# A change to a kernel

A Trainium2 kernel in raw Bass. Each change is traced through the code before it is run; then its result is given, and at the end why.

## The inputs

From the reference program:

~~~python
D_MODEL = 1024
BATCH = 1
SEQ = 256
DEPTH = 1
ATT_Q_HEADS = 8
ATT_KV_HEADS = 2
ATT_HEAD_DIM = 64
WINDOW = 128
ATT_BLOCK = 128
GLA_HEADS = 4
GLA_DK = 64
GLA_DV = 128
GLA_GATE_RANK = 16
GLA_GATE_NORMALIZER = 16.0
GLA_CHUNK = 64
N_EXPERTS = 32
TOP_K = 4
D_EXPERT = 1024
SWIGLU_LIMIT = 7.0
SWIGLU_ALPHA = 1.702
MOE_BLOCK = 128
NORM_EPS = 1e-6
ATT_WIDTH = ATT_Q_HEADS * ATT_HEAD_DIM
ATT_KV_WIDTH = ATT_KV_HEADS * ATT_HEAD_DIM
GLA_K_WIDTH = GLA_HEADS * GLA_DK
GLA_V_WIDTH = GLA_HEADS * GLA_DV
MIX_WIDTH = ATT_WIDTH + GLA_V_WIDTH
IN_SPLITS = (ATT_WIDTH, ATT_KV_WIDTH, ATT_KV_WIDTH, GLA_K_WIDTH, GLA_K_WIDTH, GLA_V_WIDTH, GLA_V_WIDTH, GLA_GATE_RANK)
IN_WIDTH = 2 * ATT_WIDTH + 2 * ATT_KV_WIDTH + 2 * GLA_K_WIDTH + 2 * GLA_V_WIDTH + GLA_GATE_RANK - ATT_WIDTH
HEAD_DIM = 64
D_MIX = D_MODEL
RG_WIDTH = 3 * D_MIX // 8
HG_WIDTH = 3 * D_MIX // 8
SC_WIDTH = D_MIX - RG_WIDTH - HG_WIDTH
RG_HEADS = RG_WIDTH // HEAD_DIM
HG_HEADS = HG_WIDTH // HEAD_DIM
def setup_inputs(seed=0):
    out = dict(first_inputs(seed))
    for name, value in second_inputs(seed + 1).items():
        if name != "x":
            out[name + "_2"] = value
    for name, value in third_inputs(seed + 2).items():
        if name != "x":
            out[name + "_3"] = value
    return out
def setup_inputs(seed=0):
    import zlib
    import numpy as np
    out = dict(_drawn_inputs(seed))
    spreads = {}
    factors = {'rg_b_r_2': 8.0, 'rg_b_i_2': 5.813}
    for name, (base, spread) in spreads.items():
        noise = np.random.default_rng([zlib.crc32(name.encode()), seed]).standard_normal(out[name].shape)
        drawn = base * np.exp(spread * noise) if base else spread * noise
        out[name] = __import__('jax').numpy.asarray(drawn.astype(out[name].dtype))
    for name, factor in factors.items():
        out[name] = (out[name] * factor).astype(out[name].dtype)
    return out
~~~

## The kernel

This version passes the check below. Parts that the changes do not touch are left out, as marked.

~~~python
from contextlib import ExitStack
import numpy as np
import concourse.bass as bass
from concourse import mybir
F32 = mybir.dt.float32
F32R = mybir.dt.float32r
I32 = mybir.dt.int32
ALU = mybir.AluOpType
ACT = mybir.ActivationFunctionType
AX = mybir.AxisListType
MUL, ADD, SUB, MAX, MIN = ALU.mult, ALU.add, ALU.subtract, ALU.max, ALU.min
T = 256
# ... lines 13 to 18 left out
NE = 32
# ... lines 20 to 27 left out
EPS = 1e-6
# ... lines 29 to 117 left out
class Plan:
    def __init__(self, nc, ctx, A, out):
# ... lines 120 to 122 left out
        self.ps = [ctx.enter_context(nc.psum_tensor(f"bank{i}", [128, 512], F32)) for i in range(8)]
# ... lines 124 to 134 left out
    def cc(self, name):
        tile, a, n = CONST_COLS[name]
        return self.t[tile][:, a:a + n]
# ... lines 138 to 142 left out
        self.drains, self.held, self.before, self.of = {}, {}, {}, {}
# ... lines 144 to 150 left out
    def up(self, name, *key, frees=None, by=1):
        sem = self.sem(name)
        c = self.counts[name]
        c.n += by
        if key:
            if key in c.value:
                raise ValueError(f"{name} {key} twice")
            c.value[key] = c.n
        if frees is not None:
            self.drains[frees] = (name, c.n)
        return sem, by
    def at(self, name, *key):
        sem = self.sem(name)
        if not key:
            return sem, self.counts[name].n
        known = self.counts[name].known
        return sem, (1 if known is None else known[key])
    def total(self, name):
        return self.sem(name), self.counts[name].total
    def mark(self, name, *key):
        self.sem(name)
        self.counts[name].value[key] = self.counts[name].n
    def mm(self, *key):
        return self.at("mm_done", *key)
    def act(self, *key):
        return self.at("act_done", *key)
    def dve(self, *key):
        return self.at("dve_done", *key)
    def pool(self, *key):
        return self.at("pool_done", *key)
    def MM(self, *key):
        return self.up("mm_done", *key)
    def ACT(self, *key, frees=None):
        return self.up("act_done", *key, frees=frees)
    def DVE(self, *key, frees=None):
        return self.up("dve_done", *key, frees=frees)
    def POOL(self, *key):
        return self.up("pool_done", *key)
    def bank(self, e, *key, hold=False):
        b = self.rotation.pop(0)
        if not hold:
            self.rotation.append(b)
        old, self.held[b] = self.held.get(b), key
        self.of[key] = b
        if old is not None and self.known_drain is not None:
            name, value = self.known_drain[old]
            e.wait_ge(self.sem(name), value)
        return self.ps[b]
    def release(self, *key):
        self.rotation.append(self.of[key])
    def got(self, *key):
        return self.ps[self.of[key]]
# ... lines 203 to 245 left out
def met(k, e, *name, of=("mm_done", "unit_done", "act_done", "dve_done", "pool_done")):
    for flag in of:
        e.wait_ge(*k.at(flag, "meet", *name))
def meet(k, e, own, *name):
    for flag in own:
        k.mark(flag, "meet", *name)
    met(k, e, *name)
PE_, ACT_, DVE_, POOL_ = ("mm_done", "unit_done"), ("act_done",), ("dve_done",), ("pool_done",)
# ... lines 254 to 303 left out
def unit_mm(k, e, bank, u, xhi, xlo, tok=(), parts=None):
# ... lines 305 to 326 left out
def quarters():
    return [(b, h) for b in range(2) for h in range(2)]
def quarter(a, b, h):
    return a[:, b, h * 512:(h + 1) * 512]
# ... lines 331 to 333 left out
        for i, bank in enumerate(banks):
# ... lines 335 to 341 left out
def upper_act(k, e, nm, gain, bias, hi, n=KC, key="hi", frees=False):
    for c in range(n):
# ... lines 344 to 346 left out
        inc = k.ACT(nm, key, c, frees=(nm, "turn", c // 2) if frees else None)
# ... lines 348 to 353 left out
def value_dve(k, e, nm, gain, bias, c, *key):
    x, src = k.t["x"][:, c, :], k.got(nm, "turn", c // 2)[:, c % 2 * 256:(c % 2 + 1) * 256]
    inc = k.DVE(*key, frees=(nm, "turn", c // 2))
# ... lines 357 to 374 left out
    mv = k.t["moments"]
    e.wait_ge(*k.dve(nm, "var", b))
    e.activation(mv[:, b, 1:2], mv[:, b, 1:2], ACT.Sqrt).then_inc(*k.ACT(nm, "std", b))
def square_dve(k, e, nm, b):
    q = k.t["quart"]
    e.wait_ge(*k.act(nm, "sq", b, 1))
    e.wait_ge(*k.dve())
    e.scalar_tensor_tensor(k.t["moments"][:, b, 1:2], q[:, 2 * b:2 * b + 1], EPS, q[:, 2 * b + 1:2 * b + 2], ADD, ADD).then_inc(*k.DVE(nm, "var", b))
def inverse_dve(k, e, nm, b):
    mv = k.t["moments"]
    e.wait_ge(*k.act(nm, "std", b))
    e.reciprocal(mv[:, b, 1:2], mv[:, b, 1:2]).then_inc(*k.DVE(nm, "shift", b))
# ... lines 387 to 389 left out
def rms_squares_act(k, e, nm, each):
    t = k.t
    for b in range(2):
        for h in range(2):
            e.wait_ge(*each(b, h))
            squares_act(k, e, nm, quarter(t["xa"], b, h), b, h, quarter(t["unit"], b, h))
        root_act(k, e, nm, b)
def rms_unit_dve(k, e, nm, b):
    t, mv = k.t, k.t["moments"]
    inverse_dve(k, e, nm, b)
    e.wait_ge(*k.dve())
    for h in range(2):
        e.tensor_scalar(quarter(t["unit"], b, h), quarter(t["xa"], b, h), mv[:, b, 1:2], None, MUL).then_inc(*k.DVE(nm, "unit", b, h))
def rms_dve(k, e, nm, add=None):
# ... lines 404 to 412 left out
def chain_act(k, e, nm, src, done, then):
    e.activation(k.t["warm"], k.cc("ident")[:, 0:1], ACT.Sqrt).then_inc(*k.ACT())
    for b in range(2):
        for h in range(2):
            e.wait_ge(*done(b, h))
            squares_act(k, e, nm, src(b, h), b, h, quarter(k.t["scrap"], b, h))
        root_act(k, e, nm, b)
    k.mark("act_done", "meet", nm)
    rms_squares_act(k, e, then, lambda b, h: k.dve(nm, "x", b, h))
    met(k, e, nm)
def chain_dve(k, e, nm, src, row, then, frees=None):
    t, mv = k.t, k.t["moments"]
    def scaled(b, h):
        if frees:
            e.wait_ge(*k.act(nm, "sq", b, h))
        e.tensor_tensor(quarter(t["unit"], b, h), src(b, h), row[:, h * 512:(h + 1) * 512], MUL).then_inc(*k.DVE(frees=frees and frees(b, h)))
    def add(b):
        inverse_dve(k, e, nm, b)
        e.wait_ge(*k.dve())
        for h in range(2):
            e.scalar_tensor_tensor(quarter(t["xa"], b, h), quarter(t["unit"], b, h), mv[:, b, 1:2], quarter(t["xa"], b, h), MUL, ADD).then_inc(*k.DVE(nm, "x", b, h))
    for h in range(2):
        scaled(0, h)
    if not frees:
        scaled(1, 0)
    square_dve(k, e, nm, 0)
    add(0)
    if frees:
        scaled(1, 0)
    scaled(1, 1)
    square_dve(k, e, nm, 1)
    add(1)
    meet(k, e, DVE_, nm)
    square_dve(k, e, then, 0)
    rms_unit_dve(k, e, then, 0)
    square_dve(k, e, then, 1)
    rms_unit_dve(k, e, then, 1)
# ... lines 450 to 482 left out
def acc_free(k, nm):
    for b in range(2):
        for h in range(2):
            k.release(nm, "acc", b, h)
# ... lines 487 to 535 left out
    bank = k.bank(e, nm)
# ... lines 537 to 555 left out
        bank = k.bank(e, nm, c)
# ... lines 557 to 604 left out
    e.tensor_tensor_scan(k.t[f"{nm}P{r}"], k.cc(f"r{r}")[:, 0:n * 256], flat(g), 0.0, MUL, ADD).then_inc(*k.DVE(nm, "sums", r))
# ... lines 606 to 623 left out
        key = (nm, "score", li, c, par)
        out, bank = D[:, par, c:c + w, :, :].rearrange("p c b s -> p (c b) s"), k.got(*key)[:, 0:w * 256].rearrange("p (b s) -> p b s", s=128)
# ... lines 626 to 637 left out
        key = (nm, "score", 8, c, par)
# ... lines 639 to 678 left out
    one = [("b_ada", 6 * DM)] + [(n, DM) for n in ("g_pre_mix", "g_post_mix", "g_pre_ffn", "g_post_ffn")] \
# ... lines 680 to 688 left out
def lay_params(k, g, names, early, ctx):
    rows, where = 0, []
# ... lines 691 to 723 left out
def params_dve(k, e, g):
    PT, PR, _ = k.plist[g]
# ... lines 726 to 774 left out
    bank = k.bank(e, "ada", i)
# ... lines 776 to 783 left out
    row = k.t[f"row{i % 2}"]
    if i in ROW_TILES:
        bank = k.bank(e, "gate", i)
# ... lines 787 to 824 left out
    bank = k.bank(e, "gate", i)
    e.wait_ge(*k.act("ada", i))
    e.matmul(bank[:, :], k.t["pick"], late_row(k, i)).then_inc(*k.MM("flip", i))
def late_gate_pool(k, e):
    g, bias, gain = k.t["g2"], k.t["unit"][:, 1, :], k.t["g1"]
    e.wait_ge(*k.mm("pre2", "turn", 3))
    for out, row in ((bias, k.A["b_ada"][0][5 * DM:6 * DM]), (gain, k.A["g_post_ffn"][0])):
# ... lines 832 to 836 left out
    e.tensor_tensor(g, g, gain, MUL).then_inc(*k.POOL("g2", "done"))
# ... lines 838 to 895 left out
    bank = k.bank(e, "b1T")
# ... lines 897 to 901 left out
    bank = k.bank(e, "late params")
    for g in (1, 2):
        e.wait_ge(*k.total(f"params{g}"))
        for i, rows in enumerate(k.plist[g][1]):
            t = e.transpose(bank[:, (2 * g - 2 + i) * 128:(2 * g - 1 + i) * 128], rows, k.cc("ident"))
    t.then_inc(*k.MM("late params"))
def turned_dve(k, e):
# ... lines 909 to 911 left out
    for g in (1, 2):
        inc = k.DVE("params", g, frees=("late params",) if g == 2 else None)
# ... lines 914 to 920 left out
def in_unit_act(k, e, n):
# ... lines 922 to 925 left out
    bank = k.got("w_in", n)
    inc = k.ACT("in", n, frees=None if g in (2, 7, 8) else ("w_in", n))
# ... lines 928 to 952 left out
def keys_dve(k, e):
    e.wait_ge(*k.act("v"))
    bank = k.got("w_in", 5)
    for half in range(2):
        src = bank[64 - half * 64:128 - half * 64, 0:256]
        inc = k.DVE("keys", frees=("w_in", 5)) if half else k.DVE()
# ... lines 959 to 970 left out
    bank = k.bank(e, "gla", "gate")
# ... lines 972 to 1074 left out
def gla_keep_dve(k, e, l):
    S = k.t["S"]
# ... lines 1077 to 1079 left out
    for c in range(2):
        e.wait_ge(*k.mm("gla", "score", l, c))
        for par in range(2):
            key = ("gla", "score", l, c, par)
            bank, h = k.got(*key), 2 * c + par
            inc = k.DVE("gla", "keep", l, c, par, frees=key)
# ... lines 1086 to 1096 left out
        bank = k.bank(e, "gla", "out", h0)
# ... lines 1098 to 1211 left out
def gate_rows_act(k, e, sem, at, gain):
    for i, row in enumerate((k.A["b_ada"][0][at:at + DM], k.A[gain][0])):
        e.dma_start(k.t["scrap"][:, i, :], row.partition_broadcast(128)).then_inc(*k.up(sem, by=16))
def row_gate_dve(k, e, n, sem, last):
    g, rows = k.t[n], k.t["scrap"]
    e.wait_ge(*k.total(sem))
    e.wait_ge(*k.act("grow", last))
    e.tensor_tensor(g, g, rows[:, 0, :], ADD).then_inc(*k.DVE())
    e.wait_ge(*k.dve())
    e.tensor_tensor(g, g, rows[:, 1, :], MUL).then_inc(*k.DVE(n, "done"))
# ... lines 1222 to 1231 left out
def swa_scores_pe(k, e, x):
# ... lines 1233 to 1238 left out
        g, cc = gs[a // 2], a % 2
# ... lines 1240 to 1243 left out
    for par in range(2):
        e.matmul(banks[par][:, :].rearrange("p (a k) -> p a k", k=nk), t["swaident"], over(t["swamask"][:, 256 - nk:256], w),
                 start=False, stop=True, skip_group_check=True).then_inc(*k.MM("swa", "s", x, par))
# ... lines 1247 to 1256 left out
def swa_exp_act(k, e, x):
# ... lines 1258 to 1261 left out
    for i in range(2 * w):
        par, a = divmod(i, w)
        inc = k.ACT(frees=("swa", "s", x, par)) if a == w - 1 else k.ACT()
        e.activation(t[f"sap{x % 2}"][:, i * nk:(i + 1) * nk], k.got("swa", "s", x, par)[:, a * nk:(a + 1) * nk], ACT.Exp,
                     bias=t[f"smx{x}"][:, i:i + 1], accum_out=t[f"ssm{x}"][:, i:i + 1]).then_inc(*inc)
# ... lines 1267 to 1275 left out
def swa_diag_pool(k, e, x):
    w = 2 * swa_shape(x)[3]
    e.wait_ge(*k.dve("swa", "r", x))
    e.tensor_tensor(k.t[f"sdg{x}"], over(k.cc("ident"), w), along(k.t[f"ssm{x}"][:, 0:w], 128), MUL).then_inc(*k.POOL("swa", "d", x))
# ... lines 1280 to 1283 left out
        bank = k.bank(e, "swa", "t", x, par)
# ... lines 1285 to 1302 left out
    bank = k.bank(e, "swa", "pv", x)
# ... lines 1304 to 1327 left out
    acc = acc_banks(k, e, "w_out")
# ... lines 1329 to 1413 left out
    sb("S", 128, 4, 3, 128), sb("og", 128, 4, 256)
# ... lines 1415 to 1439 left out
GROUPS = [(p, s) for p in range(NE) for s in range(2 if p in WIDE else 1)]
# ... lines 1441 to 1443 left out
OF = [[n for n, (q, _) in enumerate(GROUPS) if q == p] for p in range(NE)]
def route_pe(k, e):
    t = k.t
    bank = k.bank(e, "logits4")
# ... lines 1448 to 1457 left out
    bank = k.bank(e, "logits")
# ... lines 1459 to 1464 left out
    bank, tri, one = k.bank(e, "places"), k.cc("tri"), t["one1"]
# ... lines 1466 to 1485 left out
    t, one = k.t, k.t["one1"]
    perm = t["perm"][0:NE, :]
    if c == 0:
        bank = k.bank(e, "gT")
# ... lines 1490 to 1498 left out
        bank = k.bank(e, "perm")
# ... lines 1500 to 1502 left out
def bias2_pe(k, e):
    t = k.t
    for b, hf in quarters():
        e.matmul(k.bank(e, "b2", b, hf)[:, :], t["gT"][:, b * 128:(b + 1) * 128], t["b2"][:, hf * 512:(hf + 1) * 512]).then_inc(*k.MM("b2", b, hf))
def bias2_dve(k, e):
    e.wait_ge(*k.dve())
    for b, hf in quarters():
        av = quarter(k.t["acc"], b, hf)
        e.wait_ge(*k.mm("b2", b, hf))
        e.tensor_tensor(av, k.got("b2", b, hf)[:, :], av, ADD).then_inc(*k.DVE(frees=("b2", b, hf)))
# ... lines 1513 to 1527 left out
def route_dve(k, e):
    t = k.t
    L, mask, gates, st = t["L"], t["mask2"][:, :, 0:NE], t["gates"], t["st"]
# ... lines 1531 to 1550 left out
    bank = k.got("places")
# ... lines 1552 to 1559 left out
    both = slice(0, 2 * NE)
    e.tensor_copy(t["cnt"], bank[:, 2 * NE:3 * NE]).then_inc(*k.DVE())
    e.scalar_tensor_tensor(t["keys"], bank[both, 2 * NE:3 * NE], 32.0, k.cc("keyrow")[both, :], MUL, ADD).then_inc(*k.DVE())
    e.scalar_tensor_tensor(st[both, 8:9], bank[both, 3 * NE:3 * NE + 1], 32.0, k.cc("keycol")[both, :], MUL, ADD).then_inc(*k.DVE(frees=("places",)))
    e.wait_ge(*k.dve())
    e.tensor_scalar(t["keys"], t["keys"], st[both, 8:9], None, ALU.is_gt).then_inc(*k.DVE())
    e.wait_ge(*k.dve())
    e.tensor_reduce(st[both, 9:10], t["keys"], AX.X, ADD).then_inc(*k.DVE())
    e.wait_ge(*k.dve())
    e.tensor_scalar(t["perm"], k.cc("ranks")[both, :], st[both, 9:10], None, ALU.is_equal).then_inc(*k.DVE("perm"))
# ... lines 1570 to 1572 left out
    e.tensor_reduce(st[:, 2:4], gates, AX.X, ADD).then_inc(*k.DVE())
    e.wait_ge(*k.dve())
    e.reciprocal(st[:, 2:4], st[:, 2:4]).then_inc(*k.DVE())
# ... lines 1576 to 1578 left out
    e.tensor_tensor(gates, gates, along(st[:, 2:4], NE), MUL).then_inc(*k.DVE("gates"))
    one = slice(0, NE)
    e.tensor_tensor(t["keys"][one, :], t["perm"][one, :], k.cc("capof")[one, :], MUL).then_inc(*k.DVE())
    e.wait_ge(*k.dve())
    e.tensor_reduce(st[one, 10:11], t["keys"][one, :], AX.X, ADD).then_inc(*k.DVE())
    e.wait_ge(*k.dve())
    e.tensor_scalar(t["caps"], k.cc("ident")[one, one], st[one, 10:11], None, MUL).then_inc(*k.DVE("caps"))
    e.wait_ge(*k.mm("perm"))
    bank = k.got("perm")[:, :].rearrange("p (i e) -> p i e", i=16)
# ... lines 1588 to 1593 left out
    e.tensor_reduce(st[:, 4:5], t["cnt"], AX.X, MAX).then_inc(*k.DVE())
    e.wait_ge(*k.dve())
    e.tensor_scalar(t["count"], st[:, 4:5], -0.5, 0.0, ADD, MAX).then_inc(*k.DVE("count"))
def mark_dve(k, e, n):
    t, (p, s) = k.t, GROUPS[n]
    if n >= 3:
        e.wait_ge(*k.mm("G", n - 3))
# ... lines 1601 to 1613 left out
    bank = k.bank(e, "xs", n)
# ... lines 1615 to 1627 left out
    bank = k.bank(e, "xg", n)
# ... lines 1629 to 1632 left out
def select_g_pe(k, e, n):
    bank = k.bank(e, "G", n)
# ... lines 1635 to 1637 left out
    m.then_inc(*k.MM("G", n))
# ... lines 1639 to 1648 left out
def select_g_act(k, e, n):
    if n >= 5:
        e.wait_ge(*k.mm("scatter", n - 5))
    e.wait_ge(*k.mm("G", n))
    e.activation(k.t[f"G{n % 5}"], k.got("G", n)[:, 0:256], ACT.Copy).then_inc(*k.ACT("G", n, frees=("G", n)))
# ... lines 1654 to 1657 left out
def up_pe(k, e, p, c, banks):
    t, m = k.t, k.up_load(p, c // 2)
    if c == 0:
        e.wait_ge(*k.act("xg", OF[p][-1]))
# ... lines 1662 to 1676 left out
def bias_pe(k, e, p, banks):
    t = k.t
    for n in OF[p]:
        if SLIM[n]:
            for q in range(4):
                rows = slice(q % 2 * NE, (q % 2 + 1) * NE)
# ... lines 1683 to 1685 left out
        for j in range(2):
            rows = slice(j * NE, (j + 1) * NE)
# ... lines 1688 to 1699 left out
        bank = k.got("up", n, j)
        e.tensor_scalar(t[f"sx{j}"], bank[:, 0:512:2], 7.0, None, MIN).then_inc(*k.DVE("gate", "x", n, j))
        e.tensor_scalar(a[:, j * 256:(j + 1) * 256], bank[:, 1:512:2], 7.0, -7.0, MIN, MAX).then_inc(*k.DVE(frees=("up", n, j)))
# ... lines 1703 to 1710 left out
        before = [m for m in range(n) if UPS[m] > j]
# ... lines 1712 to 1715 left out
def turn_a_pe(k, e, n):
    bank = k.bank(e, "aT", n)
    e.wait_ge(*k.dve("gate", n))
    for c in range(2 if SLIM[n] else 4):
        a = k.t[f"ab{n % 3}"][:, c * 128:(c + 1) * 128] if SLIM[n] else k.t[f"ab{n % 3}"][:, c:512:4]
        i = e.transpose(bank[:, c * 128:(c + 1) * 128], a, k.cc("ident"))
# ... lines 1722 to 1727 left out
def down_pe(k, e, p, half, banks):
    m = k.down_load(p, half)
    if half == 0:
        e.wait_ge(*k.act("aT", OF[p][-1]))
    W = k.expert_slot(m).rearrange("p (r n) -> p r n", r=4)
    e.wait_ge(*k.expert_landed(m))
    for n in OF[p]:
        for r in range(4):
            if SLIM[n]:
                a = k.t[f"aT{n % 3}"][:, half, r * 32:(r + 1) * 32]
                for h in range(4):
                    q = e.matmul(banks[n][h * 32:(h + 1) * 32, 0:256], a, W[:, r, h * 256:(h + 1) * 256], start=half + r == 0, stop=half + r == 4, skip_group_check=True)
                continue
            a = k.t[f"aT{n % 3}"][:, r, half * CAP:(half + 1) * CAP]
            for h in range(2):
                q = e.matmul(banks[n][h * CAP:(h + 1) * CAP, :], a, W[:, r, h * 512:(h + 1) * 512], start=half + r == 0, stop=half + r == 4, skip_group_check=True)
    q.then_inc(*k.up("expert_used"))
def down_act(k, e, n):
# ... lines 1746 to 1748 left out
    e.activation(k.t[f"Y{n % 3}"][:, 0:COLS[n]], k.got("down", n)[:, 0:COLS[n]], ACT.Copy).then_inc(*k.ACT("Y", n, frees=("down", n)))
def scatter_pe(k, e, n):
    t = k.t
    e.wait_ge(*k.act("Y", n))
    if SLIM[n]:
        for q in range(4):
            bank, rows = k.bank(e, "back", n, q), slice(q * 32, (q + 1) * 32)
            for b in range(2):
                i = e.matmul(bank[:, b * 256:(b + 1) * 256], t[f"G{n % 5}"][rows, b * 128:(b + 1) * 128], t[f"Y{n % 3}"][rows, 0:256])
            i.then_inc(*k.MM("back", n, q))
        k.mark("mm_done", "scatter", n)
        return
    for b in range(2):
        for h in range(2):
            bank, half = k.bank(e, "back", n, b, h), slice(h * CAP, (h + 1) * CAP)
            e.matmul(bank[:, :], t[f"G{n % 5}"][half, b * 128:(b + 1) * 128], t[f"Y{n % 3}"][half, :]).then_inc(*k.MM("back", n, b, h))
    k.mark("mm_done", "scatter", n)
def scatter_dve(k, e, n, *key):
    e.wait_ge(*k.dve())
    if SLIM[n]:
        for q in range(4):
# ... lines 1770 to 1778 stand in the diff
            av, bank = k.t["acc"][:, b, h * 512:(h + 1) * 512], k.got("back", n, b, h)[:, :]
            e.wait_ge(*k.mm("back", n, b, h))
            if n == 0:
# ... lines 1782 to 1787 stand in the diff
        if p < NE:
            ups = {n: [k.bank(e, "up", n, j, hold=True) for j in range(UPS[n])] for n in OF[p]}
        for c in range(KC):
            if p < NE:
                up_pe(k, e, p, c, ups)
            if p == 0:
                route_rest_pe(k, e, c)
            if p == LATE_AT and c == 5:
                turned_pe(k, e)
                for i in LATE:
# ... lines 1798 to 1800 left out
            if c == 1 and p >= 1:
                for n in OF[p - 1]:
                    turn_a_pe(k, e, n)
            elif c == 3 and p >= 2:
                for n in OF[p - 2]:
                    scatter_pe(k, e, n)
            elif c == 4 and p + 1 < NE:
                for n in OF[p + 1]:
                    select_x_pe(k, e, n)
                for n in OF[p + 1] + (OF[0] if p == 0 else []):
                    select_g_pe(k, e, n)
            elif c == 6 and p + 1 < NE:
                for n in OF[p + 1]:
                    turn_x_pe(k, e, n)
        if p < NE:
            bias_pe(k, e, p, ups)
# ... lines 1817 to 1822 stand in the diff
        if p < NE:
            for n in OF[p]:
# ... lines 1825 to 1832 stand in the diff
def experts_act(k, e):
    for p in range(NE + 1):
        if p >= 1:
            for n in OF[p - 1]:
                turn_a_act(k, e, n)
        if p + 1 < NE:
            for n in OF[p + 1]:
                select_x_act(k, e, n)
            for n in OF[p + 1] + (OF[0] if p == 0 else []):
                select_g_act(k, e, n)
# ... lines 1843 to 1845 left out
            for n in OF[p + 1]:
                turn_x_act(k, e, n)
        if p < NE:
            for n in OF[p]:
# ... lines 1850 to 1852 left out
        if p >= 1:
            for n in OF[p - 1]:
                down_act(k, e, n)
    k.mark("act_done", "meet", "experts")
    return over_count(k, e)
def experts_dve(k, e):
    e.wait_ge(*k.dve())
    for n in OF[0]:
        mark_dve(k, e, n)
    for p in range(NE + 1):
        if p + 1 < NE:
            for n in OF[p + 1]:
# ... lines 1865 to 1871 stand in the diff
            bias2_dve(k, e)
        if p < NE:
            for n in OF[p]:
# ... lines 1875 to 1881 stand in the diff
    if s < NSLOT // 2:
        for j in range(k.last_load - NSLOT, k.last_load):
            if j % NSLOT // 2 == s:
                _, _, _, flag, key = k.loads[j]
                e.wait_ge(*(k.lo_at(key) if flag == "lo_done" else k.at(flag, *key)))
        return
    halves = [(2 * s - NSLOT + i) % NP for i in range(2)]
    e.wait_ge(*k.used(max(u for u in range(k.last_dense + 1) if u % NP in halves)))
def experts_sp(k, e):
    expert = [0] * NE
# ... lines 1892 to 1917 left out
def overflow_sp(k, e):
# ... lines 1919 to 1921 left out
    e.wait_ge(*k.expert_free(NE * 6 - 1))
    with e.If(e.value_load(t["count"][0:1, 0:1], min_val=0, max_val=T) >= 1):
        for x in range(NE):
            W1, W2 = wview(k.A["w_mlp1"][0, x]), wview(k.A["w_mlp2"][0, x])
            for h in range(4):
                if x or h:
                    e.wait_ge(*(k.at("slow_mm_done", x, "up", h - 1) if h else k.at("slow_mm_done", x - 1, "down", 1)))
                e.dma_start(wt, W1[:, :, h * 512:(h + 1) * 512]).then_inc(*k.up("slow_in", x, "up", h, by=16))
            for hf in range(2):
                e.wait_ge(*(k.at("slow_mm_done", x, "down", 0) if hf else k.at("slow_mm_done", x, "up", 3)))
# ... lines 1932 to 1940 stand in the diff
        met(k, e, "experts")
        for x in range(NE):
            for h in range(4):
                e.wait_ge(*k.at("slow_in", x, "up", h))
                for j in range(2):
                    bank = ps[j]
                    if h:
                        e.wait_ge(*k.at("slow_dve_done", x, h - 1, j))
                    elif x:
                        e.wait_ge(*k.at("slow_dve_done", x - 1, "down", 1, 1))
# ... lines 1951 to 1955 left out
                k.mark("slow_mm_done", x, "up", h)
            e.wait_ge(*k.at("slow_dve_done", x, 3, 1))
            for hf in range(2):
                e.wait_ge(*k.at("slow_in", x, "down", hf))
                for b in range(2):
                    if hf:
                        e.wait_ge(*k.at("slow_dve_done", x, "down", 0, b))
                    for c in range(KC):
                        m = e.matmul(ps[2 + b][:, :], act[:, c, b * 128:(b + 1) * 128], wt[:, c, :], start=c == 0, stop=c == KC - 1)
                    m.then_inc(*k.up("slow_mm_done", x, "down", hf, b))
                k.mark("slow_mm_done", x, "down", hf)
        e.wait_ge(*k.at("slow_dve_done", NE - 1, "down", 1, 1))
def overflow_act(k, e, past):
    t = k.t
    with e.If(past >= 1):
        met(k, e, "experts")
        for x in range(NE):
            for h in range(4):
                for j in range(2):
# ... lines 1975 to 1981 stand in the diff
    with e.If(past >= 1):
        met(k, e, "experts")
        gov = t["gov"]
        e.tensor_tensor(gov, t["posm"], over(t["caprow"], 2), ALU.is_gt).then_inc(*k.up("slow_dve_done"))
        e.wait_ge(*k.at("slow_dve_done"))
        e.tensor_tensor(gov, gov, t["gates"], MUL).then_inc(*k.up("slow_dve_done"))
        e.wait_ge(*k.at("slow_dve_done"))
        e.tensor_scalar(gov, gov, 0.5, None, MUL).then_inc(*k.up("slow_dve_done"))
        for x in range(NE):
            for h in range(4):
                for j in range(2):
                    bank, c, out = ps[j], 4 * h + 2 * j, t["s_act"][:, 2 * h + j, :]
                    e.wait_ge(*k.at("slow_mm_done", x, h, j))
                    if h + j == 0 and x:
                        e.wait_ge(*k.at("slow_mm_done", x - 1, "down", 1))
                    e.wait_ge(*k.at("slow_dve_done"))
                    e.tensor_tensor(t["s_x"], bank[:, 0:256], b1T[:, c:c + 1, x].to_broadcast([128, 256]), ADD).then_inc(*k.up("slow_dve_done"))
                    e.tensor_tensor(out, bank[:, 256:512], b1T[:, c + 1:c + 2, x].to_broadcast([128, 256]), ADD).then_inc(*k.up("slow_dve_done"))
                    e.wait_ge(*k.at("slow_dve_done"))
                    e.tensor_scalar(t["s_x"], t["s_x"], 7.0, None, MIN).then_inc(*k.up("slow_dve_done", x, h, j, "x"))
                    e.tensor_scalar(out, out, 7.0, -7.0, MIN, MAX).then_inc(*k.up("slow_dve_done"))
                    e.wait_ge(*k.at("slow_act_done", x, h, j))
                    e.wait_ge(*k.at("slow_dve_done"))
                    e.scalar_tensor_tensor(t["s_x"], t["s_th"], 1.0, t["s_x"], ADD, MUL).then_inc(*k.up("slow_dve_done"))
                    e.wait_ge(*k.at("slow_dve_done"))
# ... lines 2007 to 2067 stand in the diff
    k.border("overflow")
    k.wide = k.t["expert"][:, NSLOT // 2, :].rearrange("p (k n) -> p k n", k=KC)
    with ExitStack() as ci:
        bi = lambda name, *sh: k.sb(name, sh, F32, ci)
        bi("htok", 128, 2, DM)
        bi("mask2", 128, 2, 2 * NE)
        for n in ("L", "gates", "posm", "gov", "gatp", "posp"):
            bi(n, 128, 2, NE)
        bi("st", 128, 16), bi("gT", NE, 512), bi("cnt", 128, NE), bi("caprow", 128, NE)
        bi("keys", 2 * NE, NE), bi("perm", 2 * NE, NE), bi("caps", NE, NE)
        k.sb("idx", [1, NE], I32, ci)
        for i in range(3):
            bi(f"P{i}", 128, 2, CAP), bi(f"Pg{i}", 128, 2, 128), bi(f"aT{i}", 128, 4, 128)
            bi(f"xg{i}", 128, KC, CAP)
        for i in range(2):
            k.t[f"xs{i}"] = flat(k.t["unit"])[:, i * 512:(i + 1) * 512]
        bi("best", 128, 2, 8), bi("whichf", 128, 2, 8), k.sb("which", [128, 2, 8], mybir.dt.uint32, ci)
        for i in range(5):
            bi(f"G{i}", 128, 256)
        for i in range(2):
            bi(f"sx{i}", 128, 256), bi(f"sh{i}", 128, 256)
        share = bi("share", 128, 3072)
        k.t["parts"] = share[:, 0:256]
# ... lines 2091 to 2099 stand in the diff
MIX_ORDER = (0, 3, 1, 2)
HEADS_A, HEADS_B = (0, 1, 6, 7), (2, 3, 4, 5)
def z_unit_pe(k, e, n):
    t, g = k.t, Z_ORDER[n]
    unit_mm(k, e, k.bank(e, "w_in_2", n), k.first["w_in_2"] + n, t["a2_hi"], t["a2_lo"], [j for j in range(2) if 2 * g + j in Z_TOK])
def z_unit_act(k, e, n):
    u = k.first["w_in_2"] + n
    split_act(k, e, u + 3)
    e.wait_ge(*k.used(u))
    e.activation(flat(pair(k.t["z"], Z_ORDER[n])), k.got("w_in_2", n)[:, :], ACT.Copy).then_inc(*k.ACT("z", n, frees=("w_in_2", n)))
# ... lines 2110 to 2124 left out
def heads2_act(k, e, nm, rt):
    e.wait_ge(*k.mm(nm))
    e.activation(rt, k.got(nm)[:, 0:256], ACT.Sqrt, bias=k.t["hg_sm"][:, 9:10]).then_inc(*k.ACT(nm, "rt", frees=(nm,)))
def rows_half_pe(k, e, acc, u, xhi, xlo, b, first):
# ... lines 2129 to 2133 left out
    for c in range(2):
        for w, x in ((hi, xhi), (hi, xlo), (lo, xhi)):
            for h in range(2):
                m = e.matmul(acc[b, h][:, :], x[:, c, b * 128:(b + 1) * 128], w[:, c, h * 512:(h + 1) * 512], start=fresh, stop=False, skip_group_check=True)
# ... lines 2138 to 2140 left out
def block2_pe(k, e):
    t = k.t
    turn_rows_pe(k, e, "mix2", done=k.dve)
    first_units_pe(k, e, [k.bank(e, "w_in_2", n) for n in range(2)], k.first["w_in_2"], ((), ()), "mix2", t["a2_hi"], t["a2_lo"])
# ... lines 2145 to 2147 left out
    acc, u = acc_banks(k, e, "w_out_2"), k.first["w_out_2"]
# ... lines 2149 to 2155 left out
        bank = k.bank(e, "hg", "out", c)
# ... lines 2157 to 2198 left out
def block2_act(k, e):
# ... lines 2200 to 2215 left out
    e.wait_ge(*k.dve("mix2", "lo", 3))
# ... lines 2217 to 2224 left out
    for c in range(3):
        e.activation(t["u"][:, c, :], t["z"][:, c, :], ACT.Identity, bias=cb[:, c:c + 1], scale=cw[:, 9 + c:10 + c]).then_inc(*k.ACT("rg", "tap", c))
# ... lines 2227 to 2251 left out
def between_act(k, e, li):
# ... lines 2253 to 2264 left out
    if li == 1:
# ... lines 2266 to 2271 left out
        for c in range(3):
            half = sm[:, 21 + c:22 + c]
            e.activation(t["a"][:, c, :], t["r"][:, c, :], ACT.Exp, bias=half, scale=half).then_inc(*k.ACT())
        e.wait_ge(*k.act())
        for c in range(3):
            half = sm[:, 21 + c:22 + c]
            e.activation(t["r"][:, c, :], t["r"][:, c, :], ACT.Tanh, bias=half, scale=half).then_inc(*k.ACT())
        e.activation(t["rb2"], t["a"], ACT.Square).then_inc(*k.ACT("rg", "t"))
    elif li == 2:
        e.wait_ge(*k.dve("rg", "b2"))
        e.activation(t["rb2"], t["rb2"], ACT.Sqrt, scale=-1.0).then_inc(*k.ACT("rg", "beta"))
# ... lines 2283 to 2286 left out
def small2_dve(k, e):
# ... lines 2288 to 2290 left out
    e.memset(sm[:, 9:10], EPS).then_inc(*k.DVE())
# ... lines 2292 to 2405 left out
    nlam, e1, zz, z2, acc = [sm[:, 3 * i:3 * i + 3] for i in range(5)]
# ... lines 2407 to 2430 left out
def add_sums_dve(k, e, nm, done, sums):
    def add(b, h):
        xa = quarter(k.t["xa"], b, h)
        e.wait_ge(*done(b, h))
        e.tensor_tensor(xa, k.got(sums, "acc", b, h)[:, :], xa, ADD).then_inc(*k.DVE(nm, "x", b, h, frees=(sums, "acc", b, h)))
# ... lines 2436 to 2438 left out
    acc = acc_banks(k, e, "ple_proj")
# ... lines 2440 to 2456 left out
    acc = acc_banks(k, e, "ple_gate")
# ... lines 2458 to 2463 left out
def conv_ffn_act(k, e):
# ... lines 2465 to 2468 left out
    for b, h in quarters():
        e.wait_ge(*done(b, h))
        e.activation(quarter(t["pp"], b, h), k.got("ple_proj", "acc", b, h)[:, :], ACT.Copy, scale=0.5).then_inc(*k.ACT("pp", b, h, frees=("ple_proj", "acc", b, h)))
# ... lines 2472 to 2498 left out
    for b, h in quarters():
# ... lines 2500 to 2503 left out
        e.activation(quarter(t["unit"], b, h), k.got("ple_gate", "acc", b, h)[:, :], ACT.Tanh, scale=0.5).then_inc(*k.ACT("ple", "tanh", b, h, frees=("ple_gate", "acc", b, h)))
    k.mark("act_done", "meet", "fin2")
    e.activation(t["warm"], k.cc("ident")[:, 0:1], ACT.Sqrt).then_inc(*k.ACT())
# ... lines 2507 to 2513 left out
def conv_ffn_dve(k, e):
# ... lines 2515 to 2540 left out
    add = add_sums_dve(k, e, "ple", done, "cf")
# ... lines 2542 to 2546 left out
    xa, unit = t["xa"], t["unit"]
    def gated(b, h):
        e.wait_ge(*k.act("ple", "tanh", b, h))
        e.wait_ge(*k.act("pp", b, h))
        e.scalar_tensor_tensor(quarter(unit, b, h), quarter(unit, b, h), 1.0, quarter(t["pp"], b, h), ADD, MUL).then_inc(*k.DVE())
        e.wait_ge(*k.dve())
        e.tensor_tensor(quarter(xa, b, h), quarter(xa, b, h), quarter(unit, b, h), ADD).then_inc(*k.DVE("fin2", "x", b, h))
# ... lines 2554 to 2608 left out
def norm_act(k, e, nm, ln, u):
    t, mv = k.t, k.t["moments"]
    gain, bias = k.V[ln + "_g_3"], k.V[ln + "_b_3"]
    def std(b):
        e.wait_ge(*k.dve(nm, "var", b))
        e.activation(mv[:, b, 1:2], mv[:, b, 1:2], ACT.Sqrt, bias=t["quart"][:, 0:1]).then_inc(*k.ACT(nm, "std", b))
    e.activation(t["warm"], k.cc("ident")[:, 0:1], ACT.Sqrt).then_inc(*k.ACT())
    std(0)
    e.wait_ge(*k.dve(nm, "shift", 0))
    for h in range(2):
        cols = slice(h * 512, (h + 1) * 512)
        e.activation(t["unit"][:, 0, cols], t["xa"][:, 0, cols], ACT.Identity, bias=mv[:, 0, 2:3], scale=mv[:, 0, 1:2]).then_inc(*k.ACT(nm, "unit", 0, h))
# ... lines 2621 to 2623 left out
def sums_dve(k, e, nm, u, scale, b, h):
    t, cols = k.t, slice(h * 512, (h + 1) * 512)
    xa = t["xa"][:, b, cols]
    e.wait_ge(*(k.used(u) if b + h == 2 else k.mm(nm, "acc", b, h)))
    e.scalar_tensor_tensor(xa, k.got(nm, "acc", b, h)[:, :], scale, xa, MUL, ADD).then_inc(*k.DVE(frees=(nm, "acc", b, h)))
    e.wait_ge(*k.dve())
    e.bn_stats(t["stats"][:, b, h, :], xa).then_inc(*k.DVE())
def mean_dve(k, e, nm, b):
    t, mv = k.t, k.t["moments"]
    e.wait_ge(*k.dve())
    e.bn_aggr(mv[:, b, 0:2], t["stats"][:, b, :, :].rearrange("p a b -> p (a b)")).then_inc(*k.DVE(nm, "var", b))
def rstd_dve(k, e, nm, b):
    mv = k.t["moments"]
    e.wait_ge(*k.act(nm, "std", b))
    e.reciprocal(mv[:, b, 1:2], mv[:, b, 1:2]).then_inc(*k.DVE(nm, "rstd", b))
def shift_dve(k, e, nm, b):
    mv = k.t["moments"]
    e.wait_ge(*k.dve())
    e.scalar_tensor_tensor(mv[:, b, 2:3], mv[:, b, 0:1], -1.0, mv[:, b, 1:2], MUL, MUL).then_inc(*k.DVE(nm, "shift", b))
def norm_dve(k, e, nm, ln, u, scale):
    t, mv = k.t, k.t["moments"]
    gain, bias = k.V[ln + "_g_3"], k.V[ln + "_b_3"]
# ... lines 2646 to 2656 left out
    for h in range(2):
        cols = slice(h * 512, (h + 1) * 512)
        e.tensor_scalar(t["unit"][:, 1, cols], t["xa"][:, 1, cols], mv[:, 1, 0:1], mv[:, 1, 1:2], SUB, MUL).then_inc(*k.DVE(nm, "unit", 1, h))
    lower_dve(k, e, nm, gain, bias, t["x_hi"], t["x_lo"])
def last_norm_act(k, e, nm):
    t, mv = k.t, k.t["moments"]
# ... lines 2663 to 2669 left out
def last_norm_pool(k, e, nm):
    t = k.t
    unit, rows = t["unit"][:, 0, 512:], t["rows"]
# ... lines 2673 to 2678 left out
    t, mv = k.t, k.t["moments"]
    def centre(b, h):
        e.scalar_tensor_tensor(quarter(t["unit"], b, h), quarter(t["xa"], b, h), mv[:, b, 0:1], t["rows"][:, 0, h * 512:(h + 1) * 512], SUB, MUL).then_inc(*k.DVE())
    def finish(b, h):
        e.scalar_tensor_tensor(quarter(t["unit"], b, h), quarter(t["unit"], b, h), mv[:, b, 1:2], t["rows"][:, 1, h * 512:(h + 1) * 512], MUL, ADD).then_inc(*k.DVE("out", b, h))
# ... lines 2684 to 2714 left out
    e.tensor_scalar(k.t["rows"], k.t["rows"], ALPHA, None, MUL).then_inc(*k.POOL())
# ... lines 2716 to 2720 left out
        e.tensor_tensor(t["xa"][:, b, :], t["unit"][:, b, :], t["rows"][:, 0, :], MUL).then_inc(*k.POOL())
        e.wait_ge(*k.pool())
        e.tensor_tensor(t["xa"][:, b, :], t["xa"][:, b, :], t["rows"][:, 1, :], ADD).then_inc(*(k.POOL(nm, "x") if b else k.POOL()))
# ... lines 2724 to 2779 left out
    e.tensor_scalar(t["rows"][:, 0, :], t["rows"][:, 0, :], ALPHA, None, MUL).then_inc(*k.POOL())
# ... lines 2781 to 2784 left out
        e.tensor_tensor(t["xa"][:, b, :], t["unit"][:, b, :], t["rows"][:, 0, :], MUL).then_inc(*(k.POOL("l0_ffn1", "x") if b else k.POOL()))
# ... lines 2786 to 2809 left out
        bank = k.bank(e, "gm", "mix", i)
# ... lines 2811 to 2821 left out
    acc = acc_banks(k, e, "gm")
# ... lines 2823 to 2839 left out
    t, mv = k.t, k.t["mv"]
# ... lines 2841 to 2864 left out
        e.activation(v, v, ACT.Identity, bias=mv[:, 0, 2:3], scale=mv[:, 0, 1:2]).then_inc(*k.ACT("gm", "unit", i))
# ... lines 2866 to 2883 left out
    v, mv = t["gv3"], t["mv"]
# ... lines 2885 to 2913 left out
        o, u, bank = t[f"tmp{i % 2}"], t[f"gel{i % 4}"], k.got("gm", "mix", i)
# ... lines 2915 to 2934 left out
def gmlp_pool(k, e):
# ... lines 2936 to 2942 left out
    for ch in range(24):
        for a, n, g in gm_groups(ch):
            e.wait_ge(*k.pool())
            e.tensor_scalar(t["mbias"][a:a + n, ch, :], t["wsum"][a:a + n, g, :], k.V["l0_gm_ln_b_3"][a:a + n, ch:ch + 1], None, MUL).then_inc(*k.POOL())
            e.wait_ge(*k.pool())
            e.tensor_tensor(t["mbias"][a:a + n, ch, :], t["mbias"][a:a + n, ch, :], t["gbs"][a:a + n, g, :], ADD).then_inc(*k.POOL())
# ... lines 2949 to 3003 left out
def nsa_in_act(k, e):
# ... lines 3005 to 3011 left out
        bank = k.got("nsa", g)
# ... lines 3013 to 3032 left out
    e.activation(t["identr"], k.cc("ident"), ACT.Copy).then_inc(*k.ACT())
# ... lines 3034 to 3069 left out
        for hf in range(2):
# ... lines 3071 to 3076 left out
def hidden_pe(k, e, nm):
    t, bank = k.t, k.bank(e, "cmp", nm, "parts")
    e.wait_ge(*k.at("hidden_in", nm))
# ... lines 3080 to 3085 left out
def hidden_part_act(k, e, nm):
# ... lines 3087 to 3091 left out
    for par in range(2):
        rows = slice(64 * par, 64 * par + 60)
        inc = k.ACT("cmp", nm, "parts", frees=("cmp", nm, "parts")) if par else k.ACT()
        e.activation(k.t["hpart"][rows, :], k.got("cmp", nm, "parts")[rows, 0:256], ACT.Copy).then_inc(*inc)
# ... lines 3096 to 3098 left out
        bank = k.bank(e, "cmp", nm, h)
# ... lines 3100 to 3111 left out
    t, bank = k.t, k.bank(e, "cmp", "k", "out")
# ... lines 3113 to 3123 left out
def compressed_k_dve(k, e):
# ... lines 3125 to 3130 left out
    for par in range(2):
        rows = slice(64 * par, 64 * par + 64)
        e.tensor_tensor(t["kbd"][rows, :, par * 15:(par + 1) * 15], t["kcm"][rows, :].rearrange("p (g n) -> p g n", g=4),
                        t["rot"][rows, :].rearrange("p (g n) -> p g n", g=4), ADD).then_inc(*(k.DVE("cmp", "k") if par else k.DVE()))
def compressed_v_pe(k, e):
    t, bank = k.t, k.bank(e, "cmp", "v", "out")
# ... lines 3137 to 3142 left out
    bank = k.got("cmp", "v", "out")[0:60, 0:256].rearrange("p (g d) -> p g d", g=4)
# ... lines 3144 to 3150 left out
    bank = k.bank(e, "short", n)
# ... lines 3152 to 3155 left out
    bank = k.bank(e, "nsa", "gates")
# ... lines 3157 to 3160 left out
def short_dve(k, e, n, step):
    t = k.t
    p, st = t[f"sp{n}"], t[f"sst{n}"]
# ... lines 3164 to 3187 left out
    bank = k.bank(e, "short", "turn", n)
# ... lines 3189 to 3195 left out
def job_scores_pe(k, e, x):
# ... lines 3197 to 3199 left out
    for cc in range(2):
# ... lines 3201 to 3205 left out
    for par in range(2):
        late = banks[par][:, :].rearrange("p (a k) -> p a k", k=nk)[:, :, n * 128:nk]
        e.matmul(late, t["identr"], over(t["maskr"], 512 // nk), start=False, stop=True, skip_group_check=True).then_inc(*k.MM("att", "s", x, par))
# ... lines 3209 to 3215 left out
def job_exp_act(k, e, x):
# ... lines 3217 to 3220 left out
    for par in range(2):
        e.wait_ge(*k.dve("att", "max", x, par))
        for a in range(w):
            i = par * w + a
            e.activation(t[f"ap{x % 3}"][:, i * nk:(i + 1) * nk], k.got("att", "s", x, par)[:, a * nk:(a + 1) * nk], ACT.Exp,
                         bias=t[f"amx{x % 4}"][:, i:i + 1], accum_out=t[f"asm{x % 4}"][:, i:i + 1]) \
# ... lines 3227 to 3243 left out
def job_weight_pool(k, e, x):
    e.wait_ge(*k.dve("att", "r", x))
    p, r = job_weighted(k, x, 1)
    e.tensor_tensor(p, p, r, MUL).then_inc(*k.POOL("att", "w", x, 1))
# ... lines 3248 to 3250 left out
        bank = k.bank(e, "att", "t", x, par)
# ... lines 3252 to 3270 left out
        bank = k.bank(e, "att", "o", n, g, hold=True)
# ... lines 3272 to 3490 left out
    ffn3_dve(k, e, "l0_ffn2")
    norm_dve(k, e, "l0_ffn2", "l0_ln3", last["l0_ffn2"], 0.5)
    ffn3_dve(k, e, "l1_ffn1")
    norm_dve(k, e, "l1_ffn1", "l1_ln1", last["l1_ffn1"], 0.5)
    nsa_in_dve(k, e)
    nsa_dve(k, e)
    ffn3_dve(k, e, "l1_ffn2")
    last_norm_dve(k, e, "l1_ffn2", last["l1_ffn2"], 0.5)
def program_pool(k, e):
    start_pool(k, e)
# ... lines 3501 to 3507 stand in the diff
    decay_less_pool(k, e, "hg", 3)
    for n in ("mix2", "fin2"):
        meet(k, e, POOL_, n)
    first_residual_pool(k, e)
    gmlp_pool(k, e)
    meet(k, e, POOL_, "gm")
    residual_pool(k, e, "l0_ffn2", "gm")
    scaled_rows_pool(k, e, "l0_ln3")
    residual_pool(k, e, "l1_ffn1", "l0_ffn2")
    scaled_rows_pool(k, e, "l1_ln1")
    residual_pool(k, e, "nsa", "l1_ffn1")
    e.wait_ge(*k.dve("l1_ffn1", "lo", 3))
    e.memset(k.t["kbd"], 0.0).then_inc(*k.POOL())
    for par in range(2):
        rows = slice(64 * par, 64 * par + 64)
        e.wait_ge(*k.pool())
        e.tensor_copy(k.t["fold60"][rows, :], k.cc("ident")[rows, 64 * par:64 * par + 60]).then_inc(*k.POOL())
    e.wait_ge(*k.pool())
    e.memset(k.t["hpart"], 0.0).then_inc(*k.POOL("cmp", "zero"))
    meet(k, e, POOL_, "nsa_in")
# ... lines 3528 to 3587 left out
~~~

## The check

Each version is built for the chip and then run in the instruction-level simulator with its race detector on. The run must end, and the outputs must be finite and agree with the reference within bounds. A version can fail by a data race, a semaphore race, a deadlock, NaN or inf, wrong values, a read of memory that it has not written, or a refusal by the build. The simulator fills memory that was never written with NaN and refuses most reads of bytes that still belong to an earlier tile.

## Change 1, to the kernel above

~~~diff
--- before.py
+++ after.py
@@ -1770,9 +1770,6 @@
             av = k.t["acc"][:, :, q * 256:(q + 1) * 256]
             e.wait_ge(*k.mm("back", n, q))
             e.tensor_tensor(av, two(k.got("back", n, q)[:, :]), av, ADD).then_inc(*k.DVE(frees=("back", n, q)))
-            if key and q % 2:
-                for b in range(2):
-                    k.mark("dve_done", *key, b, q // 2)
         return
     for b in range(2):
         for h in range(2):
@@ -1782,6 +1779,24 @@
                 e.tensor_copy(av, bank).then_inc(*k.DVE(frees=("back", n, b, h)))
             else:
                 e.tensor_tensor(av, bank, av, ADD).then_inc(*k.DVE(*((*key, b, h) if key else ()), frees=("back", n, b, h)))
+def sums_begin_pe(k, e):
+    for b, h in quarters():
+        bank = k.bank(e, "sum", "acc", b, h, hold=True)
+        e.wait_ge(*k.dve("acc", b, h))
+        e.matmul(bank[:, :], k.cc("ident"), quarter(k.t["acc"], b, h), start=True, stop=False, skip_group_check=True)
+def sums_end_pe(k, e):
+    t, n = k.t, OF[NE - 1][0]
+    e.wait_ge(*k.act("Y", n))
+    for b, h in quarters():
+        bank = k.got("sum", "acc", b, h)
+        for q in (2 * h, 2 * h + 1):
+            rows = slice(q * 32, (q + 1) * 32)
+            m = e.matmul(bank[:, q % 2 * 256:(q % 2 + 1) * 256], t[f"G{n % 5}"][rows, b * 128:(b + 1) * 128], t[f"Y{n % 3}"][rows, 0:256],
+                         start=False, stop=True, skip_group_check=True)
+        m.then_inc(*k.MM("sum", "acc", b, h))
+    acc_free(k, "sum")
+def sum_bank(k, b, h):
+    return k.got("sum", "acc", b, h)[:, :]
 SMALL_AT = 18
 def experts_pe(k, e):
     for p in range(NE + 1):
@@ -1817,6 +1832,8 @@
         if p >= 1:
             downs = {n: k.bank(e, "down", n, hold=True) for n in OF[p - 1]}
             for i in range(2):
+                if i and p == NE:
+                    sums_begin_pe(k, e)
                 down_pe(k, e, p - 1, i, downs)
             for n in OF[p - 1]:
                 k.release("down", n)
@@ -1825,8 +1842,7 @@
                 for j in range(UPS[n]):
                     k.release("up", n, j)
     past = over_count(k, e)
-    for n in OF[NE - 1]:
-        scatter_pe(k, e, n)
+    sums_end_pe(k, e)
     for flag in PE_:
         k.mark(flag, "meet", "experts")
     return past
@@ -1865,7 +1881,7 @@
                 mark_dve(k, e, n)
         if p >= 2:
             for n in OF[p - 2]:
-                scatter_dve(k, e, n)
+                scatter_dve(k, e, n, *(("acc",) if p == NE else ()))
         if p == LATE_AT:
             turned_dve(k, e)
         if p == B2_AT:
@@ -1875,7 +1891,6 @@
                 gate_dve(k, e, n)
         if p == SMALL_AT:
             small2_dve(k, e)
-    e.memset(k.t["moments"][:, :, 2:3], EPS).then_inc(*k.DVE())
     k.mark("dve_done", "meet", "experts")
     return over_count(k, e)
 def dense_left(k, e, s):
@@ -1932,9 +1947,8 @@
                 e.dma_start(wt, W2[:, :, hf * 512:(hf + 1) * 512]).then_inc(*k.up("slow_in", x, "down", hf, by=16))
         e.wait_ge(*k.at("slow_mm_done", NE - 1, "down", 1))
 def over_banks(k):
-    n = OF[NE - 1][0]
-    back = {k.of["back", n, q] for q in range(4)}
-    return [k.ps[i] for i in range(8) if i not in back]
+    sums = {k.of["sum", "acc", b, h] for b, h in quarters()}
+    return [k.ps[i] for i in range(8) if i not in sums]
 def overflow_pe(k, e, past):
     t, wt, act, ps = k.t, k.wide, k.t["s_act"], over_banks(k)
     with e.If(past >= 1):
@@ -1975,7 +1989,6 @@
                     e.wait_ge(*k.at("slow_dve_done", x, h, j, "x"))
                     e.activation(t["s_th"], t["s_x"], ACT.Tanh, scale=0.851).then_inc(*k.up("slow_act_done", x, h, j))
         e.wait_ge(*k.at("slow_dve_done", NE - 1, "down", 1, 1))
-    met(k, e, "experts", of=PE_)
     k.past("act", "overflow")
 def overflow_dve(k, e, past):
     t, b1T, ps = k.t, k.t["b1T"], over_banks(k)
@@ -2007,61 +2020,21 @@
                     e.scalar_tensor_tensor(out, out, 1.0, t["s_x"], ADD, MUL).then_inc(*k.up("slow_dve_done", x, h, j))
             for hf in range(2):
                 for b in range(2):
-                    av = t["acc"][:, b, hf * 512:(hf + 1) * 512]
+                    av = sum_bank(k, b, hf)
                     e.wait_ge(*k.at("slow_mm_done", x, "down", hf, b))
-                    e.scalar_tensor_tensor(av, ps[2 + b][:, :], t["gov"][:, b, x:x + 1], av, MUL, ADD).then_inc(*k.up("slow_dve_done", x, "down", hf, b))
+                    e.wait_ge(*k.at("slow_dve_done"))
+                    e.tensor_scalar(t["s_out"], ps[2 + b][:, :], t["gov"][:, b, x:x + 1], None, MUL).then_inc(*k.up("slow_dve_done"))
+                    e.wait_ge(*k.at("slow_dve_done"))
+                    e.tensor_tensor(av, av, t["s_out"], ADD).then_inc(*k.up("slow_dve_done", x, "down", hf, b))
         e.wait_ge(*k.at("slow_dve_done", NE - 1, "down", 1, 1))
-    met(k, e, "experts", of=PE_)
     k.past("dve", "overflow")
 def moe_out_act(k, e):
-    t, mv = k.t, k.t["moments"]
-    e.activation(t["warm"], k.cc("ident")[:, 0:1], ACT.Sqrt).then_inc(*k.ACT())
-    for b in range(2):
-        e.wait_ge(*k.dve("post2", "var", b))
-        e.activation(mv[:, b, 1:2], mv[:, b, 1:2], ACT.Sqrt, bias=mv[:, b, 2:3]).then_inc(*k.ACT("post2", "std", b))
-    k.mark("act_done", "meet", "post2")
-    rms_squares_act(k, e, "mix2", lambda b, h: k.dve("post2", "x", b, h))
-    met(k, e, "post2")
-def moe_scaled(k, e, b, h, inc):
-    e.tensor_tensor(quarter(k.t["unit"], b, h), quarter(k.t["acc"], b, h), k.t["g2"][:, h * 512:(h + 1) * 512], MUL).then_inc(*inc)
-def moe_out_pool(k, e):
+    chain_act(k, e, "post2", lambda b, h: sum_bank(k, b, h), lambda b, h: k.mm("sum", "acc", b, h), "mix2")
     met(k, e, "experts", of=PE_)
-    for h in range(2):
-        e.wait_ge(*k.dve("acc", 1, h))
-        moe_scaled(k, e, 1, h, k.POOL("post2", "scaled", h))
 def moe_out_dve(k, e):
-    t, mv, acc, st = k.t, k.t["moments"], k.t["acc"], k.t["post2_stats"]
-    def stats(b, h):
-        e.bn_stats(st[:, b, h, :], quarter(acc, b, h)).then_inc(*k.DVE())
-    def mean_square(b):
-        e.wait_ge(*k.dve())
-        e.bn_aggr(mv[:, b, 0:2], st[:, b, :, :].rearrange("p a b -> p (a b)")).then_inc(*k.DVE())
-        e.wait_ge(*k.dve())
-        e.scalar_tensor_tensor(mv[:, b, 1:2], mv[:, b, 0:1], mv[:, b, 0:1], mv[:, b, 1:2], MUL, ADD).then_inc(*k.DVE("post2", "var", b))
-    def add(b):
-        inverse_dve(k, e, "post2", b)
-        e.wait_ge(*k.dve())
-        for h in range(2):
-            if b:
-                e.wait_ge(*k.pool("post2", "scaled", h))
-            e.scalar_tensor_tensor(quarter(t["xa"], b, h), quarter(t["unit"], b, h), mv[:, b, 1:2], quarter(t["xa"], b, h), MUL, ADD).then_inc(*k.DVE("post2", "x", b, h))
-    for n in OF[NE - 1]:
-        scatter_dve(k, e, n, "acc")
-    e.wait_ge(*k.dve())
-    for b in range(2):
-        for h in range(2):
-            stats(b, h)
-        mean_square(b)
     e.wait_ge(*k.pool("g2", "done"))
-    for h in range(2):
-        moe_scaled(k, e, 0, h, k.DVE())
-    for b in range(2):
-        add(b)
-    meet(k, e, DVE_, "post2")
-    square_dve(k, e, "mix2", 0)
-    rms_unit_dve(k, e, "mix2", 0)
-    square_dve(k, e, "mix2", 1)
-    rms_unit_dve(k, e, "mix2", 1)
+    chain_dve(k, e, "post2", lambda b, h: sum_bank(k, b, h), k.t["g2"], "mix2", lambda b, h: ("sum", "acc", b, h))
+    met(k, e, "experts", of=PE_)
 def lay_moe(k, c):
     k.sb("acc", [128, 2, DM], F32, c)
     k.last_dense, k.last_load = len(k.units) - 1, len(k.loads)
@@ -2091,9 +2064,8 @@
         k.t["hits"] = share[:, 256:512].rearrange("p (b j e) -> p b j e", b=2, j=4)
         for i in range(3):
             k.t[f"ab{i}"], k.t[f"Y{i}"] = share[:, i * 1024:i * 1024 + 512], share[:, i * 1024 + 512:(i + 1) * 1024]
-        bi("post2_stats", 128, 2, 2, 6)
         k.t["s_act"] = share[:, 0:2048].rearrange("p (a b) -> p a b", a=KC)
-        k.t["s_x"], k.t["s_th"] = share[:, 2048:2304], share[:, 2304:2560]
+        k.t["s_x"], k.t["s_th"], k.t["s_out"] = share[:, 2048:2304], share[:, 2304:2560], share[:, 2560:3072]
 RG = (("rg_w_r_2", "BD0", "r", 15), ("rg_w_i_2", "BD1", "ig", 18))
 Z_ORDER = (4, 5, 3, 0, 1, 2, 9, 10, 11, 8, 7, 6)
 Z_TOK = (12, 13, 14)
@@ -3501,7 +3473,6 @@
     meet(k, e, POOL_, "post1")
     late_gate_pool(k, e)
     meet(k, e, POOL_, "experts")
-    moe_out_pool(k, e)
     meet(k, e, POOL_, "post2")
     e.wait_ge(*k.dve("mix2", "unit", 1, 1))
     decay_pool(k, e, "hg", k.t["hD"])
~~~

### Trace

1. The diff, hunk by hunk.
 - `scatter_dve` loses the marks `*key, b, q // 2` in its slim branch.
 - New `sums_begin_pe`, `sums_end_pe` and `sum_bank` use four held banks ("sum","acc",b,h), reading `acc`, `G`, `Y` and `ident`.
 - `experts_pe` calls `sums_begin_pe` between the two down halves at p = 32, and `sums_end_pe` replaces the last scatter.
 - `experts_dve` passes key "acc" at p = 32 and drops the EPS memset of `moments[:, :, 2:3]`.
 - `over_banks` now excludes the four sum banks. Two `met(experts)` calls after the overflow are removed.
 - The overflow adds into the sum banks through the new `s_out`.
 - post2 moves to `chain_act`/`chain_dve`. `moe_out_pool` and `post2_stats` go away.

2. Key "acc". `e.wait_ge(*k.dve("acc", b, h))` needs four recorded keys. At p = 32 DVE runs `scatter_dve(k, e, n, *(("acc",) ...))` for OF[30]. The full-width branch records `(*key, b, h)` for all four quarters when n is not 0. The slim branch now records none, so a slim group in OF[30] would leave `known[key]` missing. The definition of `SLIM` is left out. The printed lines show only that the last group is slim, because the old `over_banks` asks for `"back", n, q` of OF[31]. This remains a possible build failure that the printed lines do not establish.

3. Banks at p = 32. The up banks of p = 31 were released at that trip's end. At p = 32 there is a turn bank at c = 1, the back banks of OF[30] at c = 3, and one held down bank. The four sum banks come out of the remaining seven. A sum bank that last held a back or aT tile waits for that tile's recorded drain. DVE drains the back banks in the same trip and ACT drains aT before `down_act`. Neither drain needs the second down half, so there is no cycle.

4. Is the first sum matmul legal and complete? `start=True, stop=False` with the fp32 identity writes 128 partitions by 512 columns: one 2 KiB bank, all quadrants, every bit set. The down matmuls that follow go to another bank, so they do not clear these bits. The matmuls in `sums_end_pe` have `start=False` and add to the seeded copy. The seed comes from PE and not from a vector write, so the Trainium skill's warning about seeds does not bite. The values close.

5. Who writes the operands of `sums_end_pe`? `Y` comes from `down_act`, under `k.act("Y", n)`. `G` for the last group was copied by the same ACT queue in an earlier trip, with its own increment of `act_done` before Y's. Both are covered by the Y wait.

6. Now the two accumulating matmuls for one bank. With (b, h) = (0, 0), q takes 0 and 1:
 - q = 0 uses rows 0:32 of `G` and `Y` and writes bank columns 0:256 on partitions 0 to 127.
 - q = 1 uses rows 32:64 and writes columns 256:512 of the same bank, on the same partitions.
 For h = 1 the rows are 64:96 and 96:128, again one bank. Each matmul has contraction 32, so its operands start in a different 32-row strip and it occupies a different row tile. Could both be writing at once? The Trainium skill (TensorE page) says matmuls in distinct row groups run concurrently, starting about 4 ns apart, while 256 columns take above 100 ns of streaming. The loop has no wait between q = 2h and q = 2h + 1, and the only increment is on the second.

7. Does program order on PE save the pair? The columns are disjoint and completions are in program order, so the sums come out right on paper. The PSUM page of the Trainium skill is specific, though. Two TensorE writes from different row tiles of one tiling mode into one bank and quadrant raise a collision, reported at four or more fp32 columns. Disjoint columns are no defence for a bank. Here the overlap is 256 columns on all four quadrants, and it recurs in each of the four banks.

8. Compare the removed route. The old last group went through `scatter_pe`, where `k.bank(e, "back", n, q)` gives each row strip q its own bank and puts the two b halves side by side in it. Those two matmuls share a row tile. The full-width branch also has one strip per bank. The slim DVE side then needs the awkward `two(...)` view over `q * 256`. The new layout regroups by (b, h) and puts two strips into each bank, so the separation is lost. The question of step 6 stays open as a bank conflict.

9. The overflow. `over_banks` leaves exactly four banks, and the code uses `ps[0]` to `ps[3]`. `s_out` is `share[:, 2560:3072]`, the bytes of `Y2`. `met(k, e, "experts")` precedes the first write and waits for PE's mark, which is set after `sums_end_pe`. Each new instruction waits for `slow_dve_done` of its predecessor. `tensor_tensor(av, av, s_out)` has one PSUM input and an fp32 PSUM output, which is legal. ACT leaves the block only after the last `slow_dve_done`, so its later reads of the sums are ordered.

10. The post2 chain. `chain_act` waits for `mm("sum","acc",b,h)`, squares from the bank into `scrap`, and counts "sq". `chain_dve` with `frees` waits for that same "sq" before it reads the same bank, so ACT and DVE never meet in it. The drain key `("sum","acc",b,h)` matches the held key, so later reuse waits properly. `g2` and POOL's use of `unit` are covered by `k.pool("g2", "done")`. `square_dve` adds EPS as an immediate, so the removed memset is not missed. The removed PE `met` calls reappear after the chain on ACT and DVE. What else may share `scrap` is left out.

11. Removed `moe_out_pool`: its waits on "acc" and its "post2 scaled" increments go together with the DVE waits for them. POOL still meets "experts" and "post2". DVE's `meet(post2)` comes after `add(1)`, so nothing waits on a vanished key.

12. Weighing. The value flow, drains, overflow ordering and post2 handoff all close. The missing "acc" key depends on an unseen table. What stands in printed lines is the pair of neighbouring PE matmuls from different 32-row strips into one bank and the same quadrants, with no wait between them. The forecast is a PSUM bank conflict in `sums_end_pe`. The doubt is whether the checker models concurrent row tiles; if it does not, the arithmetic would agree with the reference.

Verdict before the run: it fails with a data race (chance of passing: 45 in 100).

### Result

The version failed with a data race.

~~~text
PsumBankConflict: PSUM bank conflict (core 0): PE WRITE(bank3) and the earlier PE WRITE(bank3) both use PSUM bank 3, partitions 0-31, and nothing orders them: the earlier instruction is PE instruction #3458 and engine PE is only synchronized with PE instructions through #3457. PSUM collision: two Tensor Engine matmuls from different row tiles (stationary operands at SBUF partitions 0 and 32, tiling mode 32x128) write the same PSUM bank quadrant (partitions 0-127 and 0-127) without ordering. The PE array runs different row tiles of one tiling mode concurrently; on trn2 this is NRT error 1004 (PSUM_COLLISION) at 4 or more fp32 columns per matmul and silently wrong sums at 1-2 columns.
Prior Instruction I-4668 :  PE Matmult wait:S[act_done]>=341 out=[dt.float32@bank3_set:[[512, 128], [1, 256]]] in=[dt.float32@share_114_set+512:[[3072, 32], [1, 256]], dt.float32@G3_108_set:[[256, 32], [1, 128]]] start_tensor_calc=False stop_tensor_calc=True tile_size=(32, 128) tile_position=(0, 0) 
Current Instruction I-4669 :  PE Matmult out=[dt.float32@bank3_set+256:[[512, 128], [1, 256]]] in=[dt.float32@share_114_set+98816:[[3072, 32], [1, 256]], dt.float32@G3_108_set+8192:[[256, 32], [1, 128]]] start_tensor_calc=False stop_tensor_calc=True tile_size=(32, 128) tile_position=(32, 0)  update:S[mm_done]++1
~~~

## Trying a fix

Steps 6 and 7 found this: PE instruction I-4669 from partition 32 writes bank3 while nothing orders it behind I-4668 from partition 0. The repair supplies a completion wait between the q = 2h and q = 2h + 1 matmuls in all four sum banks.

~~~diff
--- before.py
+++ after.py
@@ -1792,7 +1792,9 @@
         for q in (2 * h, 2 * h + 1):
             rows = slice(q * 32, (q + 1) * 32)
+            if q % 2:
+                e.wait_ge(*k.mm())
             m = e.matmul(bank[:, q % 2 * 256:(q % 2 + 1) * 256], t[f"G{n % 5}"][rows, b * 128:(b + 1) * 128], t[f"Y{n % 3}"][rows, 0:256],
                          start=False, stop=True, skip_group_check=True)
-        m.then_inc(*k.MM("sum", "acc", b, h))
+            m.then_inc(*(k.MM("sum", "acc", b, h) if q % 2 else k.MM()))
     acc_free(k, "sum")
 def sum_bank(k, b, h):
~~~

The even strip's matmul now raises mm_done on completion, and PE waits for exactly that count before the odd strip enters the same bank. The keyed count still belongs to the second matmul, so readers see both halves. Four increments are added, all by PE and all counted by the plan, and no wait forms a cycle. The remaining risk is a fault hidden behind this stop, chiefly in the post2 chain, where the sharing of scrap is left out. Chance of passing: 82 in 100.

The patched version passed the check.

The run confirms that a completion wait inside each pair removes the conflict and that nothing hidden behind it fails the check, `post2` chain included; the patched version was not run on a chip. The patch cures the fault. It gives up the overlap of the two strips of a bank, and the later banks' matmuls, which need no such order, queue behind each wait too.

## Why change 1 failed

The deciding rule is in the message and on the PSUM page of the Trainium skill: two TensorE writes from different row tiles of one tiling mode into one bank and quadrant need ordering, disjoint columns or not. Queue order does not supply it. Before the change, `k.bank(e, "back", n, q)` protected these lines by giving each strip its own bank. A chip would be harmed too: by the skill page, such writes raise error 1004 at four or more fp32 columns.

The trace in hindsight. The forecast was right, and steps 6 and 7 decided it; both hold. Step 3's "remaining seven" holds if `OF[NE - 1]` has one group, as the code's `[0]` suggests: the turn and back banks go straight back into the rotation, and only the down bank is held. Step 2's open doubt about the key "acc" is settled: the program was built, and the patched version passed with the same marks. Step 12's doubt, whether the checker models concurrent row tiles, is settled too: it does. Step 10 left the other users of `scrap` unseen, and the passing run met no fault there.

To carry over. When matmuls on slices of fewer than 128 rows are regrouped by output bank, check that two matmuls from different row tiles of one tiling mode do not write one bank and quadrant without a wait for the first one's completion or an explicit drain between them, even at disjoint columns.
